# A change to a kernel

A Trainium2 kernel in raw Bass. Each change is traced through the code before it is run; then its result is given, and at the end why.

## The inputs

From the reference program:

~~~python
D_MODEL = 1024
BATCH = 1
SEQ = 256
DEPTH = 2
CHUNK = 64
HEAD_DIM = 64
D_POOL = D_MODEL // 4
POOL_WINDOWS = (2, 4, 8, 16)
N_POOL_GROUPS = len(POOL_WINDOWS)
POOL_GROUP = D_POOL // N_POOL_GROUPS
D_CHUNK = 3 * D_MODEL // 8
N_CHUNK_HEADS = D_CHUNK // HEAD_DIM
LEFT_CHUNKS = 8
BAND = (LEFT_CHUNKS + 1) * CHUNK
REL_CLIP = 128
D_SB = D_MODEL - D_POOL - D_CHUNK
N_SB_HEADS = D_SB // HEAD_DIM
SB_BLOCK = 128
D_IN = D_POOL + 3 * D_CHUNK + 3 * D_SB
D_FF = ((8 * D_MODEL // 3 + 127) // 128) * 128
N_EXPERTS = 8
TOP_K = 2
D_FF_EXPERT = D_FF
N_DENSE = (DEPTH + 1) // 2
N_MOE = DEPTH // 2
ALPHA = (2.0 * DEPTH) ** 0.25
BETA = (8.0 * DEPTH) ** -0.25
LN_EPS = 1e-5
RMS_EPS = 1e-6
NEG_INF = -1e30
DEPTH_2 = 4
N_MIXERS = 3
ROT_DIM = HEAD_DIM // 4
ROPE_THETA = 500000.0
NORM_EPS = 1e-6
D_FF_2 = 4 * D_MODEL
DIFF_HEADS = D_MODEL // (2 * HEAD_DIM)
DIFF_QK_WIDTH = DIFF_HEADS * 2 * HEAD_DIM
DIFF_V_DIM = 2 * HEAD_DIM
DENSE_Q_BLOCK = 128
MOBA_BLOCK = 256
def setup_inputs(seed=0):
    out = dict(first_inputs(seed))
    for name, value in second_inputs(seed + 1).items():
        if name != "x":
            out[name + "_2"] = value
    return out
def setup_inputs(seed=0):
    import zlib
    import numpy as np
    out = dict(_drawn_inputs(seed))
    spreads = {}
    factors = {'pool_scale': 3.129,
     'mlp_norm_g_2': 3.296,
     'diff_lam_q2_2': 4.708,
     'diff_subln_g_2': 3.842,
     'swa_b_in_2': 26.092,
     'swa_sinks_2': 18.114,
     'final_norm_g_2': 7.827}
    for name, (base, spread) in spreads.items():
        noise = np.random.default_rng([zlib.crc32(name.encode()), seed]).standard_normal(out[name].shape)
        drawn = base * np.exp(spread * noise) if base else spread * noise
        out[name] = __import__('jax').numpy.asarray(drawn.astype(out[name].dtype))
    for name, factor in factors.items():
        out[name] = (out[name] * factor).astype(out[name].dtype)
    return out
~~~

## The kernel

This version passes the check below. Parts that the changes do not touch are left out, as marked.

~~~python
import math
from contextlib import ExitStack
import concourse.bass as bass
from concourse import mybir
F32 = mybir.dt.float32
F32R = mybir.dt.float32r
I32 = mybir.dt.int32
U32 = mybir.dt.uint32
ALU = mybir.AluOpType
ACT = mybir.ActivationFunctionType
AX = mybir.AxisListType
P = 128
S, D = 256, 1024
# ... lines 14 to 25 left out
HYB, DIFF, MOBA, SWA = range(4)
KIND = [HYB, HYB, DIFF, MOBA, SWA, DIFF]
NL = len(KIND)
NSOFT = {HYB: 6, DIFF: 16, MOBA: 16, SWA: 16}
NSTICK = {HYB: 6, DIFF: 0, MOBA: 0, SWA: 0}
VW = {HYB: 64, DIFF: 128, MOBA: 64, SWA: 64}
OGRP = {HYB: 3, DIFF: 2, MOBA: 4, SWA: 4}
# ... lines 33 to 131 left out
def build(nc, A, out, bias_scratch):
    with ExitStack() as ctx:
        def sb(name, shape, dt=F32, scope=ctx):
# ... lines 135 to 220 left out
        bank = [ctx.enter_context(nc.psum_tensor(f"bank{i}", [P, 512], F32)) for i in range(8)]
# ... lines 222 to 263 left out
        pt_done, pt_ready = sem("pt_done"), sem("pt_ready")
# ... lines 265 to 287 left out
        def as_rows(t):
            return t[:, :].rearrange("p (k d) -> p k d", k=2)
        def wait_used(engine, u):
            name, value = PLAN.freed[u]
            engine.wait_ge({"used": used[u % NR], "proj_done": proj_done, "gate_done": gate_done,
                            "up_done": up_done, "step_done": step_done, "gate_a": gate_a, "up_a": up_a}[name], value)
        def h_of(l):
            return h_mix if KIND[l] == HYB else h_qkv
        def tokens(e):
            return (odd_hi, odd_lo) if e % 2 else (xt_hi, xt_lo)
        def results(e):
            return [t[:, :, :].rearrange("p k s -> p (k s)").rearrange("p (t d) -> p t d", t=NT) for t in tokens(e)]
        def gather_at(i, place):
            return {(1, 2): 0, (2, 1): 1, (2, 2): 2, (3, 0): 3, (3, 1): 4, (3, 2): 5, (4, 0): 6, (4, 1): 7}.get((i, place))
        def gather_bank(e, g):
            return bank[(0, 1, 4, 5, 6, 7, 2, 3)[g] if e == 0 else 3]
        def first_late(l):
            return len(CHUNKS[KIND[l]]) - LATE[KIND[l]]
        def proj_bank(l, c, t):
            if c >= first_late(l):
                return bank[(3, 5)[t]]
            return bank[4 + c + 2 * t] if c < 2 else bank[4 + 2 * (c % 2) + t]
        def step_units(l, s):
            return PLAN.gate[l][0] if KIND[l] == HYB and s % 2 == 0 else PLAN.up[l][0 if KIND[l] == HYB else s % 2]
        def step_bank(l, s):
            return bank[(4, 5, 0, 2 if KIND[l] == HYB else 1)[s]]
        def nat_place(l, g, t):
            return (h_f, sg)[g][:, t * 512:(t + 1) * 512]
        def nat_bank(l, t):
            return bank[(6 if KIND[l] == HYB else 2) + t]
        def nat_cols(h, g, t):
            return h[:, g].rearrange("p (f s) -> p f s", s=S)[:, :, t * P:(t + 1) * P]
        def source(q):
            return x if KIND[q // 3] == HYB and q % 3 != 1 else y
        def mixed_block(l, n):
            return (3, 0, 2, 1)[n] if KIND[l] == HYB else n
        def turned_at(l):
            return {HYB: (2, 3, 0, 1), DIFF: (3, 2, 0, 1)}.get(KIND[l], (2, 2, 0, 1))
        def mixed_bank(l, s):
            b = bank[turned_at(l)[s]]
            return (b[:, :].rearrange("p (k s) -> p k s", k=4) if s < 2 and KIND[l] != HYB else
                    b[:, :].rearrange("p (t k s) -> p t k s", t=NT, k=2))
        def mixed_cols(x_t, l, s):
            if s < 2 and KIND[l] != HYB:
                return x_t[:, 0:4, s * P:(s + 1) * P]
            n = mixed_block(l, s)
            return x_t[:, 2 * n:2 * n + 2, :].rearrange("p k (t s) -> p t k s", t=NT)
        def last_units(l):
            n = len(WIDTHS[KIND[l]])
            return PLAN.down[l][n - 2] + PLAN.down[l][n - 1]
        def late_parts(l):
            return 2 * LATE[KIND[l]] * len(PLAN.proj[l][-1])
        def late_part(l, p):
            n = 2 * len(PLAN.proj[l][-1])
            return first_late(l) + p // n, p % n // 2, p % 2
        def part_at(l, i):
            steps = (0, 1, 2, 4, 6, 8, 10, 12) if KIND[l] == DIFF else range(late_parts(l))
            return steps.index(i) if i in steps else None
        def late_used(l, i):
            n = late_parts(l)
            if KIND[l] == DIFF:
                return [(PLAN.proj[l][4 + u // 2][u % 2], half) for u in range(3) for half in range(2)
                        if i == (19 if (u, half) == (2, 1) else 4 * u + 2 + 2 * half)]
            last = {HYB: (5, 6), SWA: (3, 6)}.get(KIND[l], (1, 5))
            return [(PLAN.proj[l][late_part(l, p)[0]][late_part(l, p)[1]], half) for p in range(1, n, 2)
                    for half in range(2) if i - p == (last if p == n - 1 else (1, 2))[half]]
        def stick_z(p):
            return z[:, 2 * p:2 * p + 2] if p < 2 else pt[:, 0:2]
        def stick_e(p):
            return (y[:, p, D_POOL:] if p < 2 else es_last[:]).rearrange("p (h c) -> p h c", h=2)
        def stick_a(p):
            return (h_mix[:, p, STICKS:STICKS + 768] if p < 2 else zm_last).rearrange("p (h c) -> p h c", h=2)
        def stick_mask(at):
            return cst[:, at:at + 384].rearrange("p c -> p () c").broadcast_to([P, 2, 384])
        def turn_bank(l, j):
            if KIND[l] == HYB:
                return bank[3 if j == 2 else 2]
            return bank[2 if j <= late_parts(l) or KIND[l] == DIFF else 2 + j // 2 % 2]
        def pairs_before(l, j):
            g = (HEAD0[l] + j) // 2
            return g, g if turn_bank(l, j) is turn_bank(l, j - 2) else g - 1
        def head_qk(l, j):
            return qk[j % 2 * HD:(j % 2 + 1) * HD, (HEAD0[l] + j) // 2 % 4]
        def pt_at(l, j):
            return 4 if j + 3 <= late_parts(l) else 4 + j % 2
        def pt_bank(l, j):
            if KIND[l] == DIFF:
                return bank[{10: 2, 12: 0, 14: 1}.get(j, 4)]
            if KIND[l] != HYB and j >= 12:
                return bank[(3, 0, 1, 3)[j - 12]]
            return bank[pt_at(l, j)]
        def head_cols(l, j):
            k = KIND[l]
            if k == HYB:
                return D_POOL + j * HD, D_POOL + D_CHUNK + j * HD, D_POOL + 2 * D_CHUNK + j * HD
            if k == DIFF:
                return j * HD, D + j * HD, 2 * D + (j // 2) * 2 * HD
            if k == MOBA:
                return j * HD, D + j * HD, 2 * D + j * HD
            return j * HD, D + (j // 8) * HD, D + 2 * HD + (j // 8) * HD
        def pair_cols(l, j):
            if j < NSTICK[KIND[l]]:
                return stick_cols(j)[0:2]
            q, k = head_cols(l, j - NSTICK[KIND[l]])[0:2]
            return q, TWICE + j // 8 * P if KIND[l] == SWA else k
        def stick_cols(j):
            base = STICKS
            return base + j * HD, base + D_SB + j * HD, base + 2 * D_SB + j * HD
        def rotate(engine, link, parts, tmp_at):
            at, todo = 0, []
            for h0, n in parts:
                heads = h_qkv[:, :, h0 * HD:(h0 + n) * HD].rearrange("p t (h c) -> p t h c", c=HD)
                x1, x2 = heads[:, :, :, 0:8], heads[:, :, :, 8:16]
                w = NT * n * 8
                tmp = [tmp_at[:, at + i * w:at + (i + 1) * w].rearrange("p (t h c) -> p t h c", t=NT, c=8)
                       for i in range(4)]
                at += 4 * w
                for i, (a, c) in enumerate(((x1, 0), (x2, 1), (x2, 0), (x1, 1))):
                    table = cos_sin[:, c].rearrange("p t c -> p t () c").broadcast_to([P, NT, n, 8])
                    ins = engine.tensor_tensor(tmp[i], a, table, ALU.mult)
                todo.append((x1, x2, tmp))
            link(ins)
            for x1, x2, tmp in todo:
                engine.tensor_tensor(x1, tmp[0], tmp[1], ALU.subtract)
                ins = engine.tensor_tensor(x2, tmp[2], tmp[3], ALU.add)
            return ins
        block = ctx.enter_context(nc.Block())
        @block.sync
        def _(sp):
            sp.dma_start(cst[:, 0:P], A["cst"][:, 0:P]).then_inc(ident_loaded, 16)
            def load_x(t, cols=slice(0, D)):
                sp.dma_start(x[:, t, cols], A["x"][0, t * P:(t + 1) * P, cols]).then_inc(
                    x_first[t] if cols.stop < D else x_loaded[t], 16)
            def load(u):
                if u >= NR:
                    wait_used(sp, u - NR)
                place, src = raw[u % NR][:, :], A["units"][u]
                if u == 0:
                    place, src = (a.rearrange("p (k f) -> p k f", k=4) for a in (place, src))
                    for i in range(3):
                        sp.dma_start(place[:, i], src[:, i]).then_inc(first_loaded[i], 16)
                        if i == 0:
                            load_x(0, slice(512, D))
                    place, src = place[:, 3], src[:, 3]
                sp.dma_start(place, src).then_inc(loaded[u % NR], 16)
                if u == 0:
                    load_x(1, slice(0, 512))
            def load_units(units):
                for u in units:
                    load(u)
            gains = [A["g_mix"][0], A["ln1_g"][0], A["ln1_b"][0], A["ln2_g"][0], A["ln2_b"][0],
                     A["g_mix"][1], A["ln1_g"][1], A["ln1_b"][1], A["ln2_g"][1], A["ln2_b"][1]]
            for l in range(4):
                gains += [A["attn_norm_g_2"][l], A["mlp_norm_g_2"][l]]
            gains.append(A["final_norm_g_2"])
            next_gain = [0]
            def load_gains(n):
                for _ in range(n):
                    u = next_gain[0]
                    if u >= 3:
                        sp.wait_ge(gain_used, u - 2)
                    sp.dma_start(gain[u % 3][:], gains[u].partition_broadcast(P)).then_inc(gain_loaded[u % 3], 16)
                    next_gain[0] += 1
            def for_pool():
                sp.dma_start(pool_m[:], A["pool_m"]).then_inc(got["pool_m"], 16)
                sp.dma_start(pool_w[:], A["pool_w"].rearrange("l g c d -> c l g d")).then_inc(got["pool_w"], 16)
                sp.dma_start(pool_scale[:], A["pool_scale"].partition_broadcast(P)).then_inc(got["pool_scale"], 16)
            def small():
                sp.dma_start(pos_i[:], A["positions_2"][0].rearrange("(t p) -> p t", p=P),
                             allow_slow_non_contiguous=True).then_inc(got["pos"], 16)
                for i, n in enumerate(("diff_lam_q1_2", "diff_lam_k1_2", "diff_lam_q2_2", "diff_lam_k2_2")):
                    sp.dma_start(lam_in[:, i], A[n].partition_broadcast(P)).then_inc(got["lam"], 16)
                sp.dma_start(subg[:, 0:2], A["diff_subln_g_2"].rearrange("d p -> p d"),
                             allow_slow_non_contiguous=True).then_inc(got["subg"], 16)
# ... lines 462 to 597 left out
        def _(pe):
# ... lines 599 to 617 left out
            def turn_mixed(l, s):
                if KIND[l] in (MOBA, SWA):
                    pe.wait_ge(o_read, OG0[l] + (2, 2, 3, 4)[s])
                else:
                    pe.wait_ge(normed, NORMED0[l] + ((4, 4, 6, 6) if KIND[l] == HYB else (4, 4, 6, 8))[s])
                for i in range(4):
                    if s < 2 and KIND[l] != HYB:
                        t, k = s, i
                    else:
                        t, k = i // 2, 2 * mixed_block(l, s) + i % 2
                    mm = pe.transpose(bank[turned_at(l)[s]][:, i * P:(i + 1) * P], y[:, t, k * P:(k + 1) * P], ident)
                mm.then_inc(turned, 1)
# ... lines 630 to 779 left out
            def out_project_diff(l):
                q = 3 * l + 1
                out_rows(l, 1, 0)
                turn_mixed(l, 2)
# ... lines 784 to 786 left out
                turn_mixed(l, 3)
# ... lines 788 to 794 left out
            def out_project(l):
# ... lines 796 to 801 left out
                if KIND[l] == HYB:
# ... lines 803 to 805 left out
                    turn_mixed(l, 2)
                else:
                    turn_mixed(l, 2)
                    rows(1, 0)
                turn_mixed(l, 3)
# ... lines 811 to 1180 left out
                turn(5, 1)
                keep_on(5, 8)
                router(1)
                keep_on(5, 10)
                rank()
                keep_on(5, 5)
                pe.wait_ge(counted, 1)
                def tokens_of(e):
                    return pe.value_load(count[0:1, e:e + 1], min_val=0, max_val=S)
                counts = [tokens_of(0)]
                n = counts[0]
                for g in range(8):
                    if g == 4:
                        pe.wait_ge(xn_lo_ready, NT)
                    gather(0, g)
                for what, i in ((gate_of, 0), (up_of, 0), (gate_of, 1), (turn_hidden, 0), (up_of, 1)):
                    narrow_or_wide(n, what, 0, i)
                    if what is not turn_hidden:
                        counts.append(tokens_of(len(counts)))
                for e in range(N_EXP):
                    if 1 <= e < 4:
                        counts.append(tokens_of(len(counts)))
                    expert(e, counts[e - 1] if e else None, counts[e], counts[e + 1] if e + 1 < N_EXP else None)
            def turn_heads(l, j):
                h = h_of(l)
                if j and pairs_before(l, j)[1]:
                    pe.wait_ge(qk_ready, pairs_before(l, j)[1])
                for i, col in enumerate(pair_cols(l, j)):
                    for t in range(NT):
                        mm = pe.transpose(turn_bank(l, j)[:, (2 * i + t) * P:(2 * i + t + 1) * P],
                                          h[:, t, col:col + P], ident)
                mm.then_inc(qk_turned, 1)
            def soft_heads(l):
                kind = KIND[l]
                n, dv, og, late = NSOFT[kind], VW[kind], OGRP[kind], late_parts(l)
                for i in range(n + (5 if kind == DIFF else 4)):
                    if i == 0:
                        project_late(l, 0)
                        if kind == HYB:
                            stick_sums(l, 2)
                            pe.wait_ge(proj_ev, EV0[l] + 8)
                        if kind != HYB:
                            pe.wait_ge(rope_done, ROPE0[l] + (2 if kind == SWA else 1))
                    if i == 1:
                        pe.wait_ge(proj_ev, EV0[l] + 2 * first_late(l))
                    if i == 2 and kind == HYB:
                        pe.wait_ge(pool_read, l + 1)
                    if i == late + 2 and kind != DIFF:
                        pe.wait_ge(proj_ev, EV0[l + 1])
                    if i == 8 and kind == SWA:
                        pe.wait_ge(late_rope_done, 1)
                    elif i == 8 and kind != HYB:
                        pe.wait_ge(rope_done, ROPE0[l] + 2)
                    if i < n and i % 2 == 0:
                        turn_heads(l, NSTICK[kind] + i)
                    if i == 0 and kind == HYB:
                        stick_values(l, 0)
                    if i == 1:
                        if kind == HYB:
                            pe.wait_ge(arg_ready, STICK0[l] + NSTICK[HYB])
                        project_late(l, 1)
                    if i % 2 == 1 and i < n:
                        pair_scores(l, i - 1)
                    if i == n - 3 and kind in (MOBA, SWA):
                        turn_mixed(l, 0)
                    if i > 1 and part_at(l, i) is not None:
                        project_late(l, part_at(l, i))
                        if kind == HYB:
                            if i == 2:
                                pe.wait_ge(proj_ev, proj_at(l, 4, 1))
                            stick_values(l, i - 1)
                    if kind == DIFF:
                        if i % 2 == 1 and 0 <= i - 5 < n:
                            turn_pair(l, i - 5)
                        if i == n - 2:
                            pe.wait_ge(proj_ev, EV0[l + 1])
                        if i % 2 == 0 and 0 <= i - 6 < n:
                            pair_values(l, i - 6)
                        if i in (n - 1, n + 2):
                            turn_mixed(l, (i - n + 1) // 3)
                        if i == n + 1:
                            pe.wait_ge(t_lo, 4 * (3 * l + 1) + 1)
                            out_rows(l, 0, 0, (0,))
                        if i == n + 3:
                            out_rows(l, 0, 0, (1,))
                    j = i - 3
                    if 0 <= j < n and kind != DIFF:
                        s = SOFT0[l] + j
                        pe.wait_ge(p_ready, s + 1)
                        if s:
                            pe.wait_ge(pt_ready, s if j and pt_at(l, j) == pt_at(l, j - 1) else s - 1)
                        if kind in (MOBA, SWA) and j in (13, 14):
                            pe.wait_ge(z_read, HEAD0[l] + j + 2)
                        for m in range(3):
                            mm = pe.transpose(pt_bank(l, j)[:, m * P:(m + 1) * P],
                                              z[:, s % 4, m * P:(m + 1) * P], ident)
                        mm.then_inc(pt_done, 1)
                    if i == n + 1 and kind in (MOBA, SWA):
                        out_rows(l, 0, 0, (1,))
                    if i == n + 2 and kind in (MOBA, SWA):
                        turn_mixed(l, 1)
                    j = i - 4
                    if 0 <= j < n and kind != DIFF:
                        s = SOFT0[l] + j
                        if j == 0:
                            pe.wait_ge(proj_ev, EV0[l] + {HYB: 12, SWA: 2}.get(kind, 10))
                        pe.wait_ge(pt_ready, s + 1)
                        values(l, pt[:, s % 4], dv, og, NSTICK[kind] + j, head_cols(l, j)[2])
                    if i == n - 1 and kind in (MOBA, SWA):
                        pe.wait_ge(t_lo, 4 * (3 * l + 1) + 1)
                        out_rows(l, 0, 0, (0,))
                    if i == n + 1 and kind == HYB:
                        for s in range(2):
                            turn_mixed(l, s)
            def turn_pair(l, j):
                s = SOFT0[l] + j
                pe.wait_ge(combined, SOFT0_DIFF[l] + j // 2 + 1)
                if s:
                    pe.wait_ge(pt_ready, s if pt_bank(l, j) is pt_bank(l, j - 2) else s - 2)
                for m in range(3):
                    mm = pe.transpose(pt_bank(l, j)[:, m * P:(m + 1) * P], z[:, s % 4, m * P:(m + 1) * P], ident)
                mm.then_inc(pt_done, 2)
            def pair_values(l, j):
                s, o = SOFT0[l] + j, OG0[l] + j // 2
                if j == 0:
                    pe.wait_ge(proj_ev, EV0[l] + 10)
                pe.wait_ge(pt_ready, s + 2)
                pe.wait_ge(o_read, o - 1)
                b, w, vcol = bank[6 + o % 2], pt[:, s % 4], head_cols(l, j)[2]
                v = [h_of(l)[:, t, vcol:vcol + P] for t in range(NT)]
                pe.matmul(b[:, 0:P], w[:, 0:P], v[0], start=True, stop=True)
                pe.matmul(b[:, P:2 * P], w[:, P:2 * P], v[0], start=True, stop=False)
                pe.matmul(b[:, P:2 * P], w[:, 2 * P:3 * P], v[1], start=False, stop=True).then_inc(pv_done, 2)
            def pair_scores(l, j):
                kind = KIND[l]
                g = HEAD0[l] + NSTICK[kind] + j
                pe.wait_ge(qk_ready, g // 2 + 1)
                if g >= 2:
                    pe.wait_ge(z_read, g)
                heads = [(bank[h], head_qk(l, NSTICK[kind] + j + h)) for h in range(2)]
                for b, q in heads:
                    pe.matmul(b[:, 0:P], q[:, 0:P], q[:, 2 * P:3 * P], start=True, stop=False, skip_group_check=True)
                for b, q in heads:
                    mm = pe.matmul(b[:, P:3 * P], q[:, P:2 * P], q[:, 2 * P:4 * P], start=False, stop=kind != HYB,
                                   skip_group_check=True)
                    if kind != HYB:
                        mm.then_inc(scored, 1)
                if kind == HYB:
                    pe.wait_ge(got["toep"], 16 * (l + 1))
                    for h, (b, _) in enumerate(heads):
                        pe.matmul(b[:, 0:P], flip8, toep[:, j + h, P:2 * P], start=False, stop=False,
                                  skip_group_check=True)
                        pe.matmul(b[:, P:3 * P], flip8, toep[:, j + h, :], start=False, stop=True,
                                  skip_group_check=True).then_inc(scored, 1)
            def values(l, w, dv, og, order, vcol):
                h = h_of(l)
                o = OG0[l] + order // og
                if order % og == 0 and o >= 2:
                    pe.wait_ge(o_read, o - 1)
                b = bank[6 + o % 2]
                at = (order % og) * dv
                half = og * dv
                pe.matmul(b[:, at:at + dv], w[:, 0:P], h[:, 0, vcol:vcol + dv], start=True, stop=True)
                pe.matmul(b[:, half + at:half + at + dv], w[:, P:2 * P], h[:, 0, vcol:vcol + dv],
                          start=True, stop=False)
                pe.matmul(b[:, half + at:half + at + dv], w[:, 2 * P:3 * P], h[:, 1, vcol:vcol + dv],
                          start=False, stop=True).then_inc(pv_done, 1)
            def stick_scores(l, p):
                for h in (2 * p, 2 * p + 1):
                    g = HEAD0[l] + h
                    pe.wait_ge(qk_ready, g // 2 + 1)
                    if g >= 2:
                        pe.wait_ge(z_read, g - 1)
                    q = head_qk(l, h)
# ... lines 1355 to 1392 left out
        def _(act):
# ... lines 1394 to 1419 left out
            def turn_mixed(l, s):
                act.wait_ge(turned, 4 * (3 * l + 1) + s + 1)
                gain = subg[:, DIFF_SLOT[l]:DIFF_SLOT[l] + 1] if KIND[l] == DIFF else 1.0
                act.activation(mixed_cols(xt_hi, l, s), mixed_bank(l, s), ACT.Identity if KIND[l] == DIFF else ACT.Copy,
                               scale=gain).then_inc(t_hi, 1)
# ... lines 1425 to 1513 left out
            def soft_heads(l):
                kind = KIND[l]
                n = NSOFT[kind]
                for i in range(max(n + (4 if kind == DIFF else 3), late_parts(l) + 6)):
# ... lines 1518 to 1521 left out
                    if i == n + 2 and kind == HYB:
                        for s in range(2):
                            turn_mixed(l, s)
# ... lines 1525 to 1535 left out
                    if i in (n - 2, n + 2) and kind in (MOBA, SWA):
                        turn_mixed(l, (i - n + 2) // 4)
                    early = kind == HYB and i < late_parts(l)
# ... lines 1539 to 1541 left out
                    if 0 <= j < n and kind == HYB:
                        s = SOFT0[l] + j
                        act.wait_ge(pt_done, s + 1)
                        act.activation(pt[:, s % 4], pt_bank(l, j)[:, 0:384], ACT.Copy).then_inc(pt_ready, 1)
                    j = i - 5
                    if 0 <= j < n and kind == DIFF and j % 2 == 0:
                        s = SOFT0[l] + j
                        act.wait_ge(pt_done, s + 2)
                        act.activation(pt[:, s % 4], pt_bank(l, j)[:, 0:384], ACT.Copy).then_inc(pt_ready, 2)
                    if kind == DIFF and i in (n - 1, n + 2):
                        turn_mixed(l, (i - n + 1) // 3)
# ... lines 1553 to 1740 left out
            for l in range(NL):
# ... lines 1742 to 1755 left out
                for s in (2, 3):
                    turn_mixed(l, s)
# ... lines 1758 to 1774 left out
        def _(dve):
# ... lines 1776 to 1806 left out
            def turn_mixed(l, s):
                dve.wait_ge(t_hi, 4 * (3 * l + 1) + s + 1)
                if KIND[l] == DIFF:
                    gain = subg[:, DIFF_SLOT[l]:DIFF_SLOT[l] + 1]
                    parts = [(mixed_cols(xt_lo, l, s), mixed_bank(l, s), mixed_cols(xt_hi, l, s))]
                    if s > 1:
                        parts = [tuple(a[:, t] for a in parts[0]) for t in range(NT)]
                    for low, src, high in parts:
                        ins = dve.scalar_tensor_tensor(out=low, in0=src, scalar=gain, in1=high.bitcast(F32),
                                                       op0=ALU.mult, op1=ALU.subtract)
                    ins.then_inc(t_lo, 1)
                else:
                    dve.tensor_tensor(mixed_cols(xt_lo, l, s), mixed_bank(l, s),
                                      mixed_cols(xt_hi, l, s).bitcast(F32), ALU.subtract).then_inc(t_lo, 1)
# ... lines 1821 to 2089 left out
                        reverse_rel()
                    if KIND[l] in (DIFF, MOBA) and c % 2 == 1:
                        turn_pairs(l, c // 2, EV0[l] + 2 * c + 2)
            def turn_pairs(l, part, evacuated):
                if l == 2 and part == 0:
                    dve.wait_ge(rope_sin, 1)
                dve.wait_ge(proj_ev, evacuated)
                ins = rotate(dve, link, ROPES[KIND[l]][part], rope_tmp[:, part])
                if KIND[l] == SWA and part == 0:
                    link(ins)
                    keys = h_qkv[:, :, D:D + 2 * HD].rearrange("p t (g c) -> p t g c", c=HD)
                    twice = h_qkv[:, :, TWICE:TWICE + 4 * HD].rearrange("p t (g i c) -> p t g i c", g=2, i=2)
                    for i in range(2):
                        ins = dve.tensor_copy(twice[:, :, :, i], keys)
                ins.then_inc(rope_done, 1)
            def combine(l, j):
                s = SOFT0[l] + j
                dve.wait_ge(root_ready, ratio_at[l, j] + 1)
                for t, c in enumerate((slice(0, P), slice(P, 3 * P))):
                    ins = dve.scalar_tensor_tensor(out=z[:, s % 4, c], in0=z[:, (s + 1) % 4, c],
                                                   scalar=rinv[:, t, j + 1:j + 2], in1=z[:, s % 4, c],
                                                   op0=ALU.mult, op1=ALU.add)
                ins.then_inc(combined, 1)
            def finish_pair(l, j):
                h, o = j // 2, OG0[l] + j // 2
                at = slice(h * P, (h + 1) * P)
                dve.wait_ge(pv_done, HEAD0[l] + j + 2)
                r = rinv[:, :, j:j + 1].broadcast_to([P, NT, P])
                link(dve.tensor_tensor(y[:, :, at], bank[6 + o % 2][:, 0:2 * P].rearrange("p (t c) -> p t c", t=NT), r,
                                       ALU.mult))
                dve.engine_nop().then_inc(o_read, 1)
                for t in range(NT):
                    ins = dve.tensor_tensor_reduce(o_tmp[:, t, 0], y[:, t, at], y[:, t, at], 1.0, 0.0, ALU.mult, ALU.add,
                                                   sq[:, t, h:h + 1])
                link(ins)
                if j + 4 < NSOFT[DIFF]:
                    ask_ratio(l, j + 4)
                ask_root(sq[:, :, h], 1.0 / P, NORM_EPS, 2)
            ratio_at = {}
            def ask_ratio(l, j):
                dve.wait_ge(p_ready, SOFT0[l] + j + 2)
                ratio_at[l, j] = asked[0]
                asked[0] += 1
                dve.reciprocal(rinv[:, :, j:j + 2], sums[:, :, j:j + 2]).then_inc(var_ready, 1)
            def finish_group(l, order, soft):
                kind = KIND[l]
                og, dv = OGRP[kind], VW[kind]
                if order % og != og - 1:
                    return
                gi = order // og
                o = OG0[l] + gi
                b = bank[6 + o % 2]
                j0 = order - og + 1
                dve.wait_ge(pv_done, HEAD0[l] + order + 1)
                src = b[:, 0:NT * og * dv].rearrange("p (t h c) -> p t h c", t=NT, c=dv)
                if not soft:
                    at = D_POOL + D_CHUNK + j0 * HD
                    link(dve.tensor_copy(y[:, :, at:at + og * HD].rearrange("p t (h c) -> p t h c", c=HD), src))
                else:
                    j0 -= NSTICK[kind]
                    j = slice(j0, j0 + og)
                    if kind == SWA:
                        link(dve.tensor_tensor(sums[:, :, j], sums[:, :, j], esink[:, :, j], ALU.add))
                    link(dve.reciprocal(rinv[:, :, j], sums[:, :, j]))
                    r = rinv[:, :, j].rearrange("p t h -> p t h ()").broadcast_to([P, NT, og, dv])
                    at = (D_POOL if kind == HYB else 0) + j0 * HD
                    link(dve.tensor_tensor(y[:, :, at:at + og * dv].rearrange("p t (h c) -> p t h c", c=dv), src, r,
                                           ALU.mult))
                dve.engine_nop().then_inc(o_read, 1)
            def soft_heads(l):
                kind = KIND[l]
                n = NSOFT[kind]
                mask = cst[:, {HYB: C_CHUNK, SWA: C_WINDOW}.get(kind, C_CAUSAL):][:, 0:384]
                if kind == SWA:
                    dve.wait_ge(got["sinks"], 16)
                    link(dve.tensor_scalar(minus_sinks[:], sinks[:], -1.0, None, ALU.mult))
                if kind == HYB:
                    early_gain = next_gain()
                for i in range(n + 4):
                    if i == 3 and kind == HYB:
                        finish_group(l, 2, False)
                    if i == 4 and kind == HYB:
                        finish_group(l, 5, False)
                    if i % 2 == 1 and i < n:
                        for j in (i - 1, i):
                            g, s = HEAD0[l] + NSTICK[kind] + j, SOFT0[l] + j
                            dve.wait_ge(scored, g + 1)
                            if s >= 4:
                                dve.wait_ge(pt_done, s - 3)
                            start = minus_sinks[:, j:j + 1] if kind == SWA else 3e38
                            for t, c in enumerate((slice(0, P), slice(P, 3 * P))):
                                ins = dve.tensor_tensor_reduce(z[:, s % 4, c], bank[g % 2][:, c], mask[:, c], -SCALE,
                                                               start, ALU.add, ALU.min, nmx[:, t, j:j + 1])
                            ins.then_inc(z_read, 1)
                    if i < late_parts(l) and kind != DIFF:
                        for u, half in late_used(l, i):
                            lo(u + NH, (half,))
                    j = i - 3
                    if j == 0 and kind == DIFF:
                        ask_ratio(l, 0)
                    if 0 <= j < n and kind == DIFF and j % 2 == 0:
                        combine(l, j)
                    if 0 <= j < n and kind not in (HYB, DIFF):
                        s = SOFT0[l] + j
                        dve.wait_ge(pt_done, s + 1)
                        dve.tensor_copy(pt[:, s % 4], pt_bank(l, j)[:, 0:384]).then_inc(pt_ready, 1)
                    if i in (n - 2, n + 2) and kind in (MOBA, SWA):
                        turn_mixed(l, (i - n + 2) // 4)
                    if i >= late_parts(l) and kind not in (HYB, DIFF):
                        for u, half in late_used(l, i):
                            if u != PLAN.proj[l][-1][-1]:
                                lo(u + NH, (half,))
                    if i == 4 and kind == HYB:
                        asked_early = early_sums(l)
                    if i == 5 and kind == HYB:
                        early_norms(early_gain, asked_early)
                    if i == n + 2 and kind == HYB:
                        for s in range(2):
                            turn_mixed(l, s)
                    if i == n - 1 and kind == DIFF:
                        turn_mixed(l, 0)
                    j = i - 4
                    if 0 <= j < n and kind != DIFF:
                        finish_group(l, NSTICK[kind] + j, True)
                    if 0 <= i - 5 < n and kind == DIFF and i % 2 == 1:
                        finish_pair(l, i - 5)
                        if i == n + 1:
                            turn_mixed(l, 1)
                    elif i == 3 and kind == DIFF:
                        ask_ratio(l, 2)
                    if kind == DIFF:
                        for u, half in late_used(l, i):
                            lo(u + NH, (half,))
                    if i < late_parts(l):
                        c, j, t = late_part(l, i)
                        if j == 1:
                            add_bias(l, c, t)
                if kind == HYB:
                    late_norm(l, early_gain)
            def sticks(l):
                third, fourth = PLAN.proj[l][2:4]
                def take_scores(p):
                    for h in (2 * p, 2 * p + 1):
                        g = HEAD0[l] + h
                        dve.wait_ge(scored, g + 1)
                        dve.tensor_scalar(stick_z(p)[:, h % 2], bank[g % 2][:, 0:384], SCALE, None,
                                          ALU.mult).then_inc(z_read, 1)
                def softplus(p):
                    dve.wait_ge(sp_log, STICK0[l] // 2 + p + 1)
                    link(dve.scalar_tensor_tensor(out=stick_e(p), in0=stick_z(p), scalar=0.0, in1=stick_e(p),
                                                  op0=ALU.max, op1=ALU.add))
                    dve.tensor_tensor(stick_e(p), stick_e(p), stick_mask(C_STRICT), ALU.mult).then_inc(sp_ready, 1)
                take_scores(0)
                take_scores(1)
                after(third[:1])
                take_scores(2)
                if l == 0:
                    dve.wait_ge(cst_loaded, 16)
                for p in range(3):
                    softplus(p)
                after(third[1:])
                dve.wait_ge(got["pool_scale"], 16)
                dve.wait_ge(pool_out, l + 1)
                dve.tensor_tensor(y[:, :, 0:D_POOL], bank[1][:, :].rearrange("p (t c) -> p t c", t=NT),
                                  pool_scale[:, l].rearrange("p c -> p () c").broadcast_to([P, NT, D_POOL]),
                                  ALU.mult).then_inc(pool_read, 1)
                dve.wait_ge(pool_read, l + 1)
                after(fourth[:1])
                stick_arguments(l, 0)
                stick_arguments(l, 1)
                after(fourth[1:])
                stick_arguments(l, 2)
            def stick_arguments(l, p):
                dve.wait_ge(zm_ready, STICK0[l] // 2 + p + 1)
                for h in range(2):
                    dve.wait_ge(c_done, STICK0[l] + 2 * p + h + 1)
                    dve.tensor_tensor(stick_a(p)[:, h], stick_a(p)[:, h], bank[4 + h][:, 0:384],
                                      ALU.subtract).then_inc(arg_ready, 1)
            def early_sums(l):
                for t in range(NT):
                    for i, (at, w) in enumerate(PARTS[0:2]):
                        to = i * STICKS
                        ins = dve.tensor_tensor_reduce(h_mix[:, t, to:to + w], y[:, t, at:at + w], y[:, t, at:at + w],
                                                       1.0 / w, 0.0, ALU.mult, ALU.add, part_sq[:, t, i:i + 1])
                link(ins)
                return ask_root(part_sq[:].rearrange("p t c -> p (t c)"), 1.0, RMS_EPS, 4)
            def scale_part(g, t, at, w, r):
                dve.scalar_tensor_tensor(out=y[:, t, at:at + w], in0=y[:, t, at:at + w], scalar=r, in1=g[:, at:at + w],
                                         op0=ALU.mult, op1=ALU.mult).then_inc(normed, 1)
            def early_norms(g, asked_root):
                r = root(asked_root)
                for t in range(NT):
                    for i, (at, w) in enumerate(PARTS[0:2]):
                        scale_part(g, t, at, w, r[:, 2 * t + i:2 * t + i + 1])
            def late_norm(l, g):
                at, w = PARTS[2]
                for t in range(NT):
                    ins = dve.tensor_tensor_reduce(h_mix[:, t, at:at + w], y[:, t, at:at + w], y[:, t, at:at + w],
                                                   1.0 / w, 0.0, ALU.mult, ALU.add, sq[:, t, 2:3])
                link(ins)
                r = root(ask_root(sq[:, :, 2], 1.0, RMS_EPS, 2))
                for t in range(NT):
                    scale_part(g, t, at, w, r[:, t:t + 1])
                dve.wait_ge(normed, NORMED0[l + 1])
                gain_done(1)
            def gates_of(l):
                after(PLAN.out[1][1:-2])
                dve.wait_ge(logits, 1)
                parts = bank[4][:, 0:32].rearrange("p (t h e) -> p t h e", t=NT, h=2)
# ... lines 2299 to 2504 left out
            for l in range(NL):
# ... lines 2506 to 2524 left out
                turn_mixed(l, 2)
                turn_mixed(l, 3)
# ... lines 2527 to 2588 left out
        kind = KIND[l]
# ... lines 2590 to 2623 left out
~~~

## The check

Each version is built for the chip and then run in the instruction-level simulator with its race detector on. The run must end, and the outputs must be finite and agree with the reference within bounds. A version can fail by a data race, a semaphore race, a deadlock, NaN or inf, wrong values, a read of memory that it has not written, or a refusal by the build. The simulator fills memory that was never written with NaN and refuses most reads of bytes that still belong to an earlier tile. The race detector takes semaphore waits and drains, with what follows from them, as order. Queue order serves between TensorE's matmuls and transposes, except in the row-tile case below; on another engine it does not order a compute instruction's write after an earlier compute instruction's read, whatever the distance. It also counts as data races, when nothing orders them, two engines on one PSUM bank and 32-partition quadrant, reads included; two matmuls from different row tiles of one tiling mode into one bank and quadrant; and two Pool instructions in which different Q7 cores both read or both write the same 16 partitions, the cores being counted from each operand's start partition. A wait on an engine's compute instruction covers its earlier compute instructions. Most reads of SBUF or PSUM bytes last written under another tensor's name are refused, padding included.

## Change 1, to the kernel above

~~~diff
--- before.py
+++ after.py
@@ -1261,7 +1261,7 @@
                         if i == n + 1:
                             pe.wait_ge(t_lo, 4 * (3 * l + 1) + 1)
                             out_rows(l, 0, 0, (0,))
-                        if i == n + 3:
+                        if i == n + 2:
                             out_rows(l, 0, 0, (1,))
                     j = i - 3
                     if 0 <= j < n and kind != DIFF:
@@ -2170,6 +2170,8 @@
                         finish_group(l, 2, False)
                     if i == 4 and kind == HYB:
                         finish_group(l, 5, False)
+                    if i == n - 1 and kind == DIFF:
+                        combine(l, i - 3)
                     if i % 2 == 1 and i < n:
                         for j in (i - 1, i):
                             g, s = HEAD0[l] + NSTICK[kind] + j, SOFT0[l] + j
@@ -2187,7 +2189,7 @@
                     j = i - 3
                     if j == 0 and kind == DIFF:
                         ask_ratio(l, 0)
-                    if 0 <= j < n and kind == DIFF and j % 2 == 0:
+                    if 0 <= j < n and kind == DIFF and j % 2 == 0 and i != n - 1:
                         combine(l, j)
                     if 0 <= j < n and kind not in (HYB, DIFF):
                         s = SOFT0[l] + j
~~~

### Trace

1. Hunks.
 - PE `soft_heads`, DIFF: `out_rows(l, 0, 0, (1,))` moves from `i == n + 3` to `i == n + 2`. With n = 16, that is from trip 19 to trip 18. It reads turned token block 0 and output weights, and writes an output bank.
 - DVE `soft_heads`: for DIFF at i = 15, `combine(l, i - 3)`, that is combine(12), is issued ahead of the score reads. It touches `z`, `rinv`, `root_ready` and `combined`.
 - DVE: the old call is masked with `i != n - 1`, so combine(12) is still issued once.

2. PE tail, by hand.
 - Trip 15: pair_scores(14), turn_pair(10), turn_mixed(0).
 - Trip 16: pair_values(10).
 - Trip 17: turn_pair(12), the `t_lo` wait, out_rows (0,).
 - Trip 18: pair_values(12), turn_mixed(1), now out_rows (1,).
 - Trip 19: turn_pair(14).
 - Trip 20: pair_values(14).
 So the only crossing is out_rows (1,) ahead of turn_pair(14).

3. Does out_rows (1,) need the token block that turn_mixed(1) has only just begun? For MOBA and SWA the (1,) call is at n + 1, before `turn_mixed(l, 1)` at n + 2, so the last argument does not pick token block 1. Block 0 was covered at trip 17 by `pe.wait_ge(t_lo, 4 * (3 * l + 1) + 1)`, which precedes trip 18.

4. Can the call collide in PSUM with what it crosses? turn_pair(14) writes `pt_bank` = bank 1. turn_mixed(1) writes bank 2, and pair_values(14) uses bank 6 or 7. The body of out_rows, with its bank, is left out. In both versions the call lies between pair_values(12) and pair_values(14). Its neighbours are TensorE instructions, and the Trainium skill's PSUM page states that matmuls start and complete in program order. Late projections, in banks 3 and 5, are covered by `pe.wait_ge(proj_ev, EV0[l + 1])` at i = 14. No printed line shows a collision.

5. Could out_rows (1,) wait for weights that come only after turn_pair(14)? On DVE, `late_used` for DIFF gives pieces at trips 2, 4, 6, 8, 10 and 19. The trip-19 piece follows finish_pair(14), which waits `pv_done` of pair_values(14) at PE trip 20. The old call preceded trip 20 as well, so it could not need that piece. DVE makes no weight piece between 10 and 19. A hidden ACT piece after its trip-19 copy is not visible, so that part stays open.

6. combine(12) inputs. Trip 13 of DVE reads scores 12 and 13, runs combine(10), then finish_pair(8). There `if j + 4 < NSOFT[DIFF]` calls ask_ratio(12), which sets `ratio_at[l, 12]` and waits `p_ready` for SOFT0 + 14. The dictionary entry exists two trips before its use, and both exponentials are finished. `dve.wait_ge(root_ready, ratio_at[l, j] + 1)` moves with the call and covers `rinv`.

7. Slots. All SOFT0 steps for DIFF share one modulus: relative to SOFT0, combine(12) reads slot 1 and writes slot 0, while scores 14 and 15 write slots 2 and 3. These are disjoint, so reversing the two creates no new WAR or RAW. PE's last read of slots 0 and 1 was turn_pair(8); the trip-13 score reads waited `pt_done` up to SOFT0 + 10, which covers it. The later reader turn_pair(12) waits `combined`, whose increment count and order are unchanged: 10, 12, 14.

8. Does scoring at trip 15 wait on something that now waits on it? Scores 14 and 15 wait `scored` and `pt_done` of SOFT0 + 11 and SOFT0 + 12. turn_pair(10) supplies 12, and needs combine(10) from trip 13 and, by its `pt_ready` wait, the copy of pair 6. PE reaches it after pair_scores(14), which needs `z_read` of scores 12 and 13. None of that waits for combine(12) or scores 14 and 15.

9. The reverse: does `root_ready` for ratio 12 depend on scores 14 and 15? Its request is issued at DVE trip 13, before them. The engine that answers is left out. If it were queued behind exp(14) and exp(15), DVE would stop at combine(12) and those exponentials would lack `z_read`, a deadlock. No printed line puts the answer there. finish_pair(8)'s ask_root is also behind the same request.

10. Neighbours. turn_mixed(0) on DVE follows at trip 15 and writes `xt_lo`, disjoint from the score outputs. finish_pair(10) waits `pv_done`, unaffected. The operands of combine are unchanged, so legality is unchanged.

11. Weighing: no race or wrong value follows from the printed lines. The riskiest access is combine(12) ahead of scores 14 and 15, closed by the ask_ratio(12) at trip 13 and the disjoint slots. The remaining risk is a hang in the unseen root service or weight conversion. The forecast is a pass.

Verdict before the run: it passes the check (chance of passing: 73 in 100).

### Result

The version failed with a data race.

~~~text
PsumBankConflict: PSUM bank conflict (core 0): PE WRITE(bank0) and the earlier DVE READ(bank0) both use PSUM bank 0, partitions 0-31, and nothing orders them: the earlier instruction is DVE instruction #1039 and engine PE is only synchronized with DVE instructions through #1036.
Prior Instruction I-30908 : DVE TENSOR_TENSOR_REDUCE_ADD_MIN out=[dt.float32@z_set+896:[[1536, 128], [1, 256]], dt.float32@nmx_set+30:[[32, 128], [1, 1]]] in=[dt.float32@bank0_set+128:[[512, 128], [1, 256]], dt.float32@cst_set+640:[[2496, 128], [1, 256]], 300000000000000000000000000000000000000, -0.125] isa_opcode=174 verify=True op_name=TENSOR_TENSOR_REDUCE_ADD_MIN rd1_en=True subdim=0 shape=CustomDveShape.TTSS imm2=0.0 row=1 perf_max=0 stateful=False 
Current Instruction I-19150 :  PE Matmult wait:S[pt_ready]>=22 out=[dt.float32@bank0_set:[[512, 128], [1, 128]]] in=[dt.float32@cst_set:[[2496, 128], [1, 128]], dt.float32@z_set:[[1536, 128], [1, 128]]] start_tensor_calc=True stop_tensor_calc=True is_transpose=True tile_size=(128, 128) tile_position=(0, 0) 
~~~

## Trying a fix

The message sets a PE transpose into bank 0 against an earlier DVE read, #1039. The read fills `z` slot 2 (896 = 2*384 + 128) and `nmx` column 14: the second half of score 14. The PE write reads slot 0 after `pt_ready` >= 22, so it is `turn_pair(2, 12)`, with s = 24 and `pt_bank` = bank 0. Its `combined` wait used to cover score 14's reads, because `combine(12)` followed them. The added call at `n - 1` puts `combine(12)` first, so the wait now ends at #1036. The write needs `z_read` for head 14, count `HEAD0[l] + 15`. Waiting in `turn_pair` keeps the early combine. Pair 14's write to bank 1 stays covered: `combine(14)` comes at trip 17, after score 15's reads.

~~~diff
--- before.py
+++ after.py
@@ -1296,4 +1296,6 @@
                 s = SOFT0[l] + j
                 pe.wait_ge(combined, SOFT0_DIFF[l] + j // 2 + 1)
+                if j == 12:
+                    pe.wait_ge(z_read, HEAD0[l] + j + 3)
                 if s:
                     pe.wait_ge(pt_ready, s if pt_bank(l, j) is pt_bank(l, j - 2) else s - 2)
~~~

The wait counts score 14's last read and so its first, in both DIFF layers. It cannot close a cycle: those reads need `scored` from `pair_scores(14)` and `pt_done` from `turn_pair(10)`, both earlier on PE. The failing run had passed `combine(12)` in layer 2, so the root answer was no hang there. What remains is the moved `out_rows` part, whose bank and weight waits are left out; likely banks 4 and 5 are free. A pass is forecast. Chance of passing: 83 in 100.

The patched version passed the check.

The run confirms that the `z_read` wait orders bank 0 in both DIFF layers and that the early `combine(12)` and `out_rows` part complete; the patched version was not run on a chip. It cures the fault and adds no more order than the bank needs. `turn_pair(12)` again waits for score 14's reads, so it gives up overlap with them, though not with score 15's. Banks 4 and 5 for `out_rows` were a guess at left-out lines.

## Why change 1 failed

By the check's rule, a PE write and a DVE read of one PSUM bank and quadrant need an order between them, and a wait on an engine's compute instruction covers its earlier compute instructions. In the passing kernel the `combined` wait in `turn_pair` supplied that order only through the place of `combine(l, 12)`, behind the trip-15 score reads. No other wait stood in: the `pt_ready` wait concerns copies of earlier pairs, and the `t_lo` wait of trip 17 follows `turn_pair`.

A chip could be harmed too. The PSUM page says TensorE writing while VectorE reads one bank and quadrant raises `PSUM_COLLISION` and mostly gives the reader wrong data, and the transpose can overwrite scores not yet read. How often the two would overlap was not measured.

The trace in hindsight. Step 7 went wrong: "The later reader turn_pair(12) waits `combined`, whose increment count and order are unchanged". The order of the increments among themselves is unchanged, but not their place relative to the score reads. The step tested only the `z` slots and took "disjoint" as enough to swap the two.

Step 4 looked up `pt_bank` for 14 alone (bank 1). The entry `12: 0`, set beside `bank[g % 2]` for score 14, would have shown that `combined` also protected bank 0. Step 11 repeats the omission by calling the access closed by `ask_ratio` and the slots.

A smaller slip in step 7: PE's `turn_pair(8)` reads slot 0 only; for DIFF, slot 1 is read by `combine`, not by PE. The hang left open in steps 5 and 9 was a doubt about unseen lines; the patched version keeps both moves and ran to the end, so neither hang occurs.

To carry over. When an increment moves ahead of other work on its engine, list what each wait on it covered through the earlier instructions, PSUM bank reads included, and not only the data that the incrementing instruction itself writes.
